# A change to a kernel

A Trainium2 kernel in Tile. Each change is traced through the code before it is run; then its result is given, and at the end why.

## The inputs

From the reference program:

~~~python
D_MODEL = 1024
BATCH = 1
SEQ = 512
DEPTH = 2
GRID_W = 64
Q_BLOCK = 128
ROPE_THETA = 10000.0
EPS = 1e-6
GQA_HEADS = 8
GQA_KV_HEADS = 2
GQA_GROUP = GQA_HEADS // GQA_KV_HEADS
GQA_HEAD_DIM = 64
GQA_WIDTH = GQA_HEADS * GQA_HEAD_DIM
GQA_KV_WIDTH = GQA_KV_HEADS * GQA_HEAD_DIM
MLA_HEADS = 8
MLA_Q_RANK = 256
MLA_KV_RANK = 128
MLA_NOPE_DIM = 64
MLA_ROPE_DIM = 32
MLA_V_DIM = 64
MLA_QK_DIM = MLA_NOPE_DIM + MLA_ROPE_DIM
MLA_WIDTH = MLA_HEADS * MLA_V_DIM
MIX_WIDTH = GQA_WIDTH + MLA_WIDTH
IN_SIZES = (GQA_WIDTH, GQA_KV_WIDTH, GQA_KV_WIDTH, MLA_Q_RANK, MLA_KV_RANK + MLA_ROPE_DIM)
IN_WIDTH = sum(IN_SIZES)
IN_OFFSETS = tuple(int(v) for v in np.cumsum(IN_SIZES)[:-1])
MEM_TOKENS = 256
MEM_HEADS = 4
MEM_HEAD_DIM = 128
MEM_WIDTH = MEM_HEADS * MEM_HEAD_DIM
N_EXPERTS = 16
EXPERT_FF = 512
EC_CAPACITY_FACTOR = 2
CHUNK = 64
D_MIX = D_MODEL
A_WIDTH = D_MIX // 4
A_HEADS = 4
A_HEAD_DIM = A_WIDTH // A_HEADS
A_BLOCK = 128
POOL_WINDOWS = (2, 4, 8, 16)
def setup_inputs(seed=0):
    out = dict(first_inputs(seed))
    for name, value in second_inputs(seed + 1).items():
        if name != "x":
            out[name + "_2"] = value
    return out
def setup_inputs(seed=0):
    import zlib
    import numpy as np
    out = dict(_drawn_inputs(seed))
    spreads = {}
    factors = {'ln_mem': 7.04, 'ln_mem_kv': 4.555, 'a_vnorm_g_2': 4.468, 'conv_b_2': 2.714}
    for name, (base, spread) in spreads.items():
        noise = np.random.default_rng([zlib.crc32(name.encode()), seed]).standard_normal(out[name].shape)
        drawn = base * np.exp(spread * noise) if base else spread * noise
        out[name] = __import__('jax').numpy.asarray(drawn.astype(out[name].dtype))
    for name, factor in factors.items():
        out[name] = (out[name] * factor).astype(out[name].dtype)
    return out
~~~

## The kernel

This version passes the check below. Parts that the changes do not touch are left out, as marked.

~~~python
import heapq
import itertools
import math
from collections import deque
from contextlib import ExitStack, contextmanager
import numpy as np
import concourse.bass as bass
import concourse.tile as tile
from concourse import mybir
F32 = mybir.dt.float32
F32R = mybir.dt.float32r
BF16 = mybir.dt.bfloat16
U32 = mybir.dt.uint32
I32 = mybir.dt.int32
AF = mybir.ActivationFunctionType
ALU = mybir.AluOpType
AX = mybir.AxisListType
P = 128
S = 512
D = 1024
T = S // P
DC = D // P
L = 2
EPS = 1e-6
HALF = 512
NEXP = 16
CAP = 64
UP_STEPS = 11
TAB1 = (("rope_g", (4, 128)), ("rope_m", (4, 64)))
TAB2 = (
    ("rot", (4, 128)), ("kdec", (8,)), ("qdecT", (4, 128)), ("dmat", (2, 4, 128)), ("gam", (4, 64)),
    ("band", (2, 4, 128)), ("bandp", (4, 16)), ("amask", (128,)),
)
PAR2 = (("bwd", (2, 128)), ("bsc", (2,)), ("awsT", (4, 128)), ("abs_", (4,)))
PARTED = 4
QL, KL, NL, RL, RL2 = 2, 2, 4, 4, 2
AHEAD, AHEAD0 = 14, 24
AHEAD1, AHEADM, AHEADR, AHEAD2, AHEADF = 12, 6, 16, 12, 12
ORDERED = mybir.EngineType.Activation, mybir.EngineType.DVE, mybir.EngineType.PE
ATT = (0, 5), (1, 1), (0, 6), (2, 2), (0, 3), (1, 4), (0, 7), (1, 8)
SCALE = "va"
MATT = (0, 0), (1, -1), (0, 0), (1, -1), (0, 0), (1, -1), (0, 0)
ORD_G = ORD_M = ""
DOWN_PARTS = ((0, 8), (8, 8), (16, 6))
def pipeline(tasks):
    todo = []
    seq = 0
    tick = 0
    tasks = iter(tasks)
    more = True
    def step(g, seq):
        r = next(g, g)
        if r is g:
            return
        dt, slot = r if r is not None else (1, -1)
        heapq.heappush(todo, (tick + dt, slot, seq, g))
    while more or todo:
        if more:
            g = next(tasks, None)
            if g is None:
                more = False
            else:
                heapq.heappush(todo, (tick, 0, seq, g))
                seq += 1
        while todo and todo[0][0] <= tick:
            _, _, q, g = heapq.heappop(todo)
            step(g, q)
        tick += 1
def drain(g):
    for _ in g:
        pass
def weights(stages):
    for st in stages:
        name, *l = st.split()
        l = [int(i) for i in l]
        both = name == "layer1"
        if both or name == "mix1":
            yield "wi2", (*l,), 8, 512
            yield "wi0", (*l,), 8, 416
            yield "wi1", (*l,), 8, 256
            yield "wqb", (*l,), 2, 768
            yield "wkvb", (*l,), 1, 1024
            yield "wo", (*l, 0), 4, 1024
            if both:
                yield "wmkv", (*l, 0), 8, 512
                yield "wmkv", (*l, 1), 8, 512
            yield "wo", (*l, 1), 4, 1024
        if both or name == "mem":
            if not both:
                yield "wmkv", (*l, 0), 8, 512
                yield "wmkv", (*l, 1), 8, 512
            yield "wmq", (*l,), 8, 512
            yield "wmo", (*l,), 4, 1024
        if name == "moe":
            for e in range(NEXP + 2):
# ... lines 96 to 114 left out
class Net:
    def __init__(self, tc, ctx, a, stages):
        self.tc, self.nc, self.ctx, self.a = tc, tc.nc, ctx, a
        self.n = 0
        self.cp = ctx.enter_context(tc.tile_pool(name="cp", bufs=1))
        self.up = ctx.enter_context(tc.tile_pool(name="up", bufs=39))
        self.sp = ctx.enter_context(tc.tile_pool(name="sp", bufs=4))
        self.pp = ctx.enter_context(tc.tile_pool(name="pp", bufs=8, space=bass.MemoryType.PSUM))
        nc = self.nc
        self.ident = self.cp.tile([P, P], F32, name="ident", tag="ident")
        nc.sync.dma_start(self.ident, a["ident"])
        self.nh = self.cp.tile([P, 8], F32, name="nh", tag="nh")
        nc.vector.memset(self.nh, -0.5)
        self.ones = self.cp.tile([P, 2], F32, name="ones", tag="ones")
        nc.vector.memset(self.ones, 1.0)
        self.x = [self.cp.tile([P, D], F32, name=f"x{t}", tag=f"x{t}") for t in range(T)]
# ... lines 131 to 133 left out
        for name, idx, C, N in weights(stages):
            key, g = (name, *idx), max(1, 1024 // N)
            self.parts[key] = -(-C // g)
            for c in range(0, C, g):
                n = min(g, C - c)
                self.queue.append((key, a[name][idx][:, c * N : (c + n) * N], n, N))
        self.ahead, self.affT = 12, None
        self.serial, self.count = itertools.count(), {}
    def nm(self, s):
        self.n += 1
        return f"{s}_{self.n}"
    def u(self, dt=F32R, shape=(P, 1024), s="u"):
        return self.up.tile(list(shape), dt, name=self.nm(s), tag="u")
    def ps(self, s="ps"):
        return self.pp.tile([P, HALF], F32, name=self.nm(s), tag="ps")
    def h(self, dt=F32, w=HALF):
        return self.wk.tile([P, HALF], dt, name=self.nm("h"), tag="h", bufs=self.hb)[:, :w]
    def h3(self, n, d, dt=F32):
        return self.h(dt, n * d).rearrange("p (n d) -> p n d", n=n)
    def sm(self, w=1, s="sm", dt=F32):
        return self.sp.tile([P, w], dt, name=self.nm(s), tag=f"sm{w}", bufs=32 if w == 1 else 12 if w < 48 else 2)
    def gain(self, i):
        g = self.u(F32, s="gB")
        self.nc.sync.dma_start(g, self.a["gains"][i : i + 1, :].partition_broadcast(P))
        return g
    def load_table(self, pool, name, src, spec):
        n = sum(math.prod(sh) for _, sh in spec)
        t = pool.tile([P, n], F32, name=self.nm(name), tag=name)
# ... lines 162 to 174 left out
    def in_order(self, *engines):
# ... lines 176 to 180 left out
        for i in self.nc.cur_bb.bb.instructions[start:]:
            if i.engine in last:
                self.tc.add_manual_dep(
# ... lines 184 to 186 left out
            if i.engine in engines:
                last[i.engine] = i.name
    def fetch(self):
        while self.queue and len(self.loaded) < self.ahead:
            key, src, n, N = self.queue.popleft()
            w = self.u(F32, s="w")
            self.nc.sync.dma_start(w[:, : n * N], src)
            self.loaded.append((key, w, n, N))
    def take(self):
        if not self.loaded:
            self.ahead, k = 1, self.ahead
            self.fetch()
            self.ahead = k
        return self.loaded.popleft()
    def parted(self, w, n, N, gain=None):
        hi, lo = self.u(s="wh"), self.u(s="wl")
        src, h, l = [v[:, : n * N] for v in (w, hi, lo)]
        if gain is None:
            self.split(src, h, l)
        else:
            self.nc.scalar.activation(h, src, AF.Copy, scale=gain)
            self.nc.vector.scalar_tensor_tensor(
                out=l, in0=src, scalar=gain, in1=h.bitcast(F32), op0=ALU.mult, op1=ALU.subtract
            )
        return [(hi[:, i * N : (i + 1) * N], lo[:, i * N : (i + 1) * N]) for i in range(n)]
    def part(self, key, out, count=1):
        for _ in range(count):
            k, w, n, N = self.take()
            assert k == key, (k, key)
            g = self.og[:, key[2] * 4 + len(out) :][:, :1] if key[0] == "wo" else None
            out += self.parted(w, n, N, g)
            del w
            self.fetch()
    def weight(self, *key):
        out = []
        self.part(key, out, self.parts[key])
        return out
    def beside(self, tasks, key, out):
        tasks = list(tasks)
        done, n = 0, self.parts[key]
        for i, t in enumerate(tasks):
            yield t
            k = (i + 1) * n // len(tasks)
            self.part(key, out, k - done)
            done = k
    def split(self, src, hi, lo):
        self.nc.scalar.activation(hi, src, AF.Copy)
        self.nc.vector.tensor_sub(lo, src, hi.bitcast(F32))
    def mm3(self, out, lh, rh, first, last):
        mm = self.nc.tensor.matmul
        mm(out, lh[0], rh[0], start=first, stop=False)
        mm(out, lh[0], rh[1], start=False, stop=False)
        mm(out, lh[1], rh[0], start=False, stop=last)
    def dense(self, out, lhs, rhs):
        n = len(rhs)
        for c in range(n):
            self.mm3(out, lhs[c], rhs[c], c == 0, c == n - 1)
    def tr(self, out, in_):
        k = in_.shape[0]
        self.nc.tensor.transpose(out, in_, self.ident[:k, :k])
    def rstd(self, ss, n, scale=1.0):
        nc = self.nc
        m, r = self.sm(n, "ms"), self.sm(n, "rs")
        nc.gpsimd.tensor_scalar(out=m, in0=ss, scalar1=scale, scalar2=EPS, op0=ALU.mult, op1=ALU.add)
        nc.gpsimd.tensor_tensor(out=r, in0=m, in1=self.nh[:, :n], op=ALU.pow)
        return r
    def norm(self, src, gB, out, w=D, sq=None):
        nc = self.nc
        ss = self.sm(1, "ss")
        nc.scalar.activation(out if sq is None else sq, src, AF.Square, accum_out=ss)
        r = self.rstd(ss, 1, 1.0 / w)
        nc.vector.scalar_tensor_tensor(out=out, in0=src, scalar=r, in1=gB, op0=ALU.mult, op1=ALU.mult)
    def norm_rows(self, src, gB):
        h = self.u(F32, s="h")
        self.norm(src, gB, h)
        return h
    def tpose4(self, h, c0):
        pt = self.ps("pt")
        for j in range(4):
            self.tr(pt[:, j * P : (j + 1) * P], h[:, (c0 + j) * P : (c0 + j + 1) * P])
        return pt
    def to_T(self, h):
        hi, lo = self.u(s="hTh"), self.u(s="hTl")
        for b in range(2):
            pt = self.tpose4(h, 4 * b)
            self.split(pt, hi[:, b * HALF : (b + 1) * HALF], lo[:, b * HALF : (b + 1) * HALF])
        return [(hi[:, c * P : (c + 1) * P], lo[:, c * P : (c + 1) * P]) for c in range(DC)]
# ... lines 274 to 286 left out
    def rope(self, out, src, C, Sn, n, d):
        nc = self.nc
        h = d // 2
        t2 = self.h3(n, d)
        def bc(ap, w):
            return ap.unsqueeze(1).broadcast_to([P, n, w])
        nc.vector.tensor_mul(t2[:, :, :h], src[:, :, h:], bc(Sn[:, :h], h))
        nc.vector.tensor_mul(t2[:, :, h:], src[:, :, :h], bc(Sn[:, h:], h))
        nc.vector.tensor_mul(out, src, bc(C, d))
        nc.vector.tensor_add(out, out, t2)
    def head_rms(self, src, out, n, d):
        nc = self.nc
        sq = self.h3(n, d)
        nc.scalar.activation(sq, src, AF.Square)
        ss = self.sm(n, "hss")
        nc.vector.tensor_reduce(out=ss, in_=sq, axis=AX.X, op=ALU.add)
        r = self.rstd(ss, n, 1.0 / d)
        nc.vector.tensor_mul(out, src, r.unsqueeze(2).broadcast_to([P, n, d]))
    def layer1(self, l, parts=("mix", "mem", "route")):
        with self.tc.tile_pool(name=self.nm("l1"), bufs=1) as self.wk:
            self.hb, self.ahead = 10, AHEAD1
            def tasks():
                if "mix" in parts:
                    yield from self.mix1(l, "mem" in parts)
                if "mem" in parts:
                    yield from self.mem(l, "mix" in parts, self.route(l) if "route" in parts else None)
            pipeline(tasks())
    def mix1(self, l, with_mem):
# ... lines 315 to 318 left out
        sg = pool.tile([P, 512], F32, name=self.nm("sg"), tag="sg")
        nc.sync.dma_start(sg, a["small_gains"][l : l + 1, :].partition_broadcast(P))
        self.og = pool.tile([P, 8], F32, name=self.nm("og"), tag="og")
# ... lines 322 to 324 left out
        def t_norm(t):
            h = self.norm_rows(self.x[t], gB)
            yield 3, -1
            hT[t] = self.to_T(h)
        for t in range(T):
            yield t_norm(t)
        rq = pool.tile([P, 4, 128], F32, name=self.nm("rq"), tag="rq")
        rk = pool.tile([P, 4, 128], F32, name=self.nm("rk"), tag="rk")
        def bc4(ap, w):
            return ap.unsqueeze(1).broadcast_to([P, 4, w])
# ... lines 335 to 407 left out
        qT = {}
        def t_q(t, w):
            acc = self.ps()
            self.dense(acc, hT[t], w)
            qn, qr = self.h3(8, 64), self.h3(8, 64)
            self.head_rms(acc.rearrange("p (h d) -> p h d", h=8), qn, 8, 64)
            yield
            self.rope(qr, qn, rq[:, t, :64], rq[:, t, 64:], 8, 64)
            qs = self.u(s="qs")
            qv = qs.rearrange("p (h i d) -> p h i d", h=8, i=2)
            self.split(qr, qv[:, :, 0], qv[:, :, 1])
            yield QL, -1
            q = self.u(s="qT")
            for b in range(2):
                pt = self.tpose4(qs.bitcast(F32), 4 * b)
                if b:
                    nc.scalar.activation(q[:, HALF:], pt, AF.Copy)
                else:
                    nc.vector.tensor_copy(q[:, :HALF], pt)
            qT[t] = q.rearrange("p (h t) -> p h t", h=8)
        w, w0, w1 = self.weight("wi2", l), [], []
        yield from self.beside([t_q(t, w) for t in range(T)], ("wi0", l), w0)
        krT += [self.u(shape=(96, 1024), s="krT") for _ in range(2)]
        yield from self.beside([t_kv(t, w0) for t in range(T)], ("wi1", l), w1)
        for t in range(T):
            yield t_lat(t, w1)
        ssq = [pool.tile([P, 4], F32, name=self.nm("ssq"), tag=f"ssq{i}") for i in range(2)]
        mg = []
        with self.in_order(ORD_G):
            for pr in range(4):
                oT = self.ps("oT")
                for half in range(2):
                    for j in range(2):
                        h = pr * 2 + j
                        pp = {}
                        def scores(sc, t, h=h):
                            nc.tensor.matmul(sc, qT[t][:, h, :], k1v[:, h // 4, :], start=True, stop=False)
                            nc.tensor.matmul(sc, qT[t][:, h, :], k2v[:, h // 4, :], start=False, stop=True)
                        def pv(phv, plv, h=h, j=j, half=half, oT=oT):
                            for c in range(4):
                                lh = [v[:, c, j * 64 : j * 64 + 128] for v in vz[h // 4]]
                                self.mm3(
                                    oT[:, half * 256 : half * 256 + 256], lh, (phv[:, :, c], plv[:, :, c]),
                                    j == 0 and c == 0, j == 1 and c == 3,
                                )
                        def evac(pr=pr, oT=oT):
                            self.head_out(mg, pr, ssq[0], [(slice(0, P), slice(0, P), oT)])
                        for i in range(2):
# ... lines 456 to 472 left out
        def t_vm(t):
            acc = self.ps()
            self.mm3(acc, [c[:, t * P : (t + 1) * P] for c in ckvT], [w_[:, 512:] for w_ in wkv], True, True)
            o = (t % 2) * HALF
            self.split(acc, vm[t // 2][:, o : o + HALF], vm[2 + t // 2][:, o : o + HALF])
            yield
# ... lines 479 to 485 left out
        def t_head(h):
            k = krT[h % 2]
            acc = self.ps("kn")
            self.mm3(acc[:64], [w_[:, h * 64 : (h + 1) * 64] for w_ in wkv], ckvT, True, True)
            self.split(acc[:64], k[:64, :HALF], k[:64, HALF:])
            q = self.u(shape=(96, 1024), s="qmT")
            pt = self.ps("qT")
            for t in range(T):
                self.tr(pt[:96, t * P : (t + 1) * P], qm[t][:, h, :])
            self.split(pt[:96], q[:, :HALF], q[:, HALF:])
            qmT[h] = q
            yield
        def t_wo(m, r, w, t, n):
            ns = slice(n * HALF, (n + 1) * HALF)
            acc = self.ps()
            self.dense(
                acc, [[c[:, t * P : (t + 1) * P] for c in cc] for cc in m], [[w_[:, ns] for w_ in ww] for ww in w]
            )
            nc.vector.scalar_tensor_tensor(
                out=self.x[t][:, ns], in0=acc, scalar=r[:, t : t + 1], in1=self.x[t][:, ns], op0=ALU.mult, op1=ALU.add
            )
            yield
        yield t_head(0)
        r = self.rstd(ssq[0], 4, 1.0 / 512)
        w = self.weight("wo", l, 0)
        for n in range(2):
            for t in range(T):
                yield t_wo(mg, r, w, t, n)
        mg2 = []
        with self.in_order(ORD_M):
            for h in range(8):
                oT = self.ps("oT")
                k = krT[h % 2]
                for half in range(2):
                    pp = {}
                    def scores(sc, t, h=h, k=k):
                        q = qmT[h]
                        self.mm3(
                            sc, (q[:, t * P : (t + 1) * P], q[:, HALF + t * P : HALF + (t + 1) * P]),
                            (k[:, :HALF], k[:, HALF:]), True, True,
                        )
                    def pv(phv, plv, h=h, half=half, oT=oT):
                        for c in range(4):
                            o = (c % 2) * HALF + h * 64
                            lh = [vm[2 * i + c // 2][:, o : o + 64] for i in range(2)]
                            self.mm3(
                                oT[:64, half * 256 : half * 256 + 256], lh, (phv[:, :, c], plv[:, :, c]), c == 0, c == 3
                            )
                    if h % 2 == 0:
                        parts = []
                    def evac(h=h, oT=oT, parts=parts):
                        j = h % 2
                        parts.append((slice(j * 64, j * 64 + 64), slice(0, 64), oT))
                        self.head_out(mg2, h // 2, ssq[1], parts[-1:], j == 0, j == 1)
                    for i in range(2):
                        if half and i == 0 and h < 7:
                            yield t_head(h + 1)
                        yield self.att_tile(
                            lambda sc, t=half * 2 + i, f=scores: f(sc, t), pp, i, pv, evac if half else None
                        )
        w = []
        if with_mem:
            self.ahead = AHEADM
            yield from self.beside(self.mem_norms(l), ("wmkv", l, 0), self.wk_)
            yield from self.beside(self.mem_keys(), ("wmkv", l, 1), self.wv_)
            yield from self.beside(self.mem_values(), ("wo", l, 1), w)
        else:
            self.part(("wo", l, 1), w, 4)
            for _ in range(3):
                yield iter(())
        r = self.rstd(ssq[1], 4, 1.0 / 512)
        tasks = [t_wo(mg2, r, w, t, n) for t in range(T) for n in range(2)]
        if with_mem:
            nts = self.norm_wide_tasks(2 + l)
            yield from self.beside(
                (x for t in range(T) for x in (tasks[2 * t], tasks[2 * t + 1], nts[t])), ("wmq", l), self.wq_
            )
        else:
            yield from tasks
    def att_tile(self, scores, pp, i, pv, evac):
        nc = self.nc
        sc = self.ps("sc")
        scores(sc)
        mx, su, rc = self.sm(1, "mx"), self.sm(1, "su"), self.sm(1, "rc")
        y = iter(ATT)
        yield next(y)
        nc.vector.tensor_reduce(out=mx, in_=sc, axis=AX.X, op=ALU.max, negate=True)
        yield next(y)
        p = self.h()
        nc.scalar.activation(p, sc, AF.Exp, bias=mx, accum_out=su)
        yield next(y)
        nc.vector.reciprocal(rc, su)
        e = SCALE[i]
        if e == "a":
            nc.scalar.activation(p, p, AF.Copy, scale=rc)
        else:
            (nc.vector if e == "v" else nc.gpsimd).tensor_scalar_mul(p, p, rc)
        yield next(y)
        if i == 0:
            pp["t"] = self.u(s="ph"), self.u(s="pl")
        hi, lo = [v[:, i * HALF : (i + 1) * HALF] for v in pp["t"]]
        pt = self.tpose4(p, 0)
        yield next(y)
        nc.scalar.activation(hi, pt, AF.Copy)
        yield next(y)
        nc.vector.tensor_sub(lo, pt, hi.bitcast(F32))
        if i == 1:
            yield next(y)
            pv(*[v.rearrange("p (i c q) -> p i c q", i=2, c=4) for v in pp["t"]])
            if evac:
                yield next(y)
                evac()
    def head_out(self, out, pr, ssq, parts, first=True, last=True):
        nc = self.nc
        if first:
            if pr % 2 == 0:
                hi, lo = self.u(s="mgh"), self.u(s="mgl")
                out.append((hi[:, :HALF], lo[:, :HALF]))
                self.mg_next = (hi[:, HALF:], lo[:, HALF:])
            else:
                out.append(self.mg_next)
            self.sq = self.h()
        h_, l_ = out[pr]
        sq = self.sq
        for dst, src, oT in parts:
            nc.scalar.activation(sq[dst], oT[src], AF.Square)
            self.split(oT[src], h_[dst], l_[dst])
        if last:
            pss = self.ps("pss")
# ... lines 615 to 622 left out
    def norm_wide_tasks(self, gi):
# ... lines 624 to 628 left out
        def t_norm(t):
            ts = slice(t * P, (t + 1) * P)
            h = self.norm_rows(self.x[t], gB)
            yield NL, -1
            for b in range(2):
                pt = self.tpose4(h, 4 * b).rearrange("p (g c t) -> p g c t", g=2, c=2)
                for g in range(2):
                    self.split(pt[:, g], v[0][2 * b + g][:, :, ts], v[1][2 * b + g][:, :, ts])
        return [t_norm(t) for t in range(T)]
    def mem_norms(self, l):
# ... lines 639 to 644 left out
        def t_norm(t):
            m = self.u(F32, s="mem")
            nc.sync.dma_start(m, a["mem"][t])
            h = self.norm_rows(m, gB)
            yield
            for b in range(2):
                pt = self.tpose4(h, 4 * b).rearrange("p (c t) -> p c t", c=4)
                self.split(pt, mv[0][b][:, :, t * P : (t + 1) * P], mv[1][b][:, :, t * P : (t + 1) * P])
        return [t_norm(t) for t in range(2)]
    def mem_keys(self):
        self.mkT = kT = [self.u(s="mkT") for _ in range(2)]
        def t_k(h):
            acc = self.ps()
            hs = slice(h * P, (h + 1) * P)
            self.dense(acc[:, :256], [[w_[:, hs] for w_ in ww] for ww in self.wk_], self.mc)
            self.split(acc[:, :256], kT[0][:, h * 256 : (h + 1) * 256], kT[1][:, h * 256 : (h + 1) * 256])
            yield
        return [t_k(h) for h in range(4)]
    def mem_values(self):
        self.mv = v = [self.u(s="mv") for _ in range(2)]
        def t_v(t):
            acc = self.ps()
            self.dense(acc, [[m[:, t * P : (t + 1) * P] for m in mm] for mm in self.mc], self.wv_)
            self.split(acc, v[0][:, t * HALF : (t + 1) * HALF], v[1][:, t * HALF : (t + 1) * HALF])
            yield
        return [t_v(t) for t in range(2)]
    def mem(self, l, prepared, route):
        nc = self.nc
        if not prepared:
            yield from self.beside(self.mem_norms(l), ("wmkv", l, 0), self.wk_)
            yield from self.beside(self.mem_keys(), ("wmkv", l, 1), self.wv_)
            yield from self.mem_values()
            yield from self.beside(self.norm_wide_tasks(2 + l), ("wmq", l), self.wq_)
        kT, v, hw, w = self.mkT, self.mv, self.hw, self.wq_
        sc_ = 128.0 ** -0.5
        qT = [[self.u(s="mq") for _ in range(2)] for _ in range(2)]
        def t_q(h, g):
            acc = self.ps()
            hs = slice(h * P, (h + 1) * P)
            gs = slice(g * 256, (g + 1) * 256)
            self.dense(acc[:, :256], [[w_[:, hs] for w_ in ww] for ww in w], [[c[:, gs] for c in cc] for cc in hw])
            o = slice((h % 2) * HALF + g * 256, (h % 2) * HALF + (g + 1) * 256)
            qh, ql = qT[0][h // 2][:, o], qT[1][h // 2][:, o]
            nc.scalar.activation(qh, acc[:, :256], AF.Copy, scale=sc_)
            nc.vector.scalar_tensor_tensor(
                out=ql, in0=acc[:, :256], scalar=sc_, in1=qh.bitcast(F32), op0=ALU.mult, op1=ALU.subtract
            )
            yield
        oT = [[self.u(s="mo") for _ in range(2)] for _ in range(2)]
        def t_att(h, g, pp):
            o = (h % 2) * HALF
            kh = [k[:, h * 256 : (h + 1) * 256] for k in kT]
            sc = self.ps("sc")
            for i in range(2):
                q0 = o + (g * 2 + i) * P
                self.mm3(sc[:, i * 256 : (i + 1) * 256], [q[h // 2][:, q0 : q0 + P] for q in qT], kh, True, True)
            scv = sc.rearrange("p (n w) -> p n w", n=2)
            mx, su, rc = self.sm(2, "mx"), self.sm(2, "su"), self.sm(2, "rc")
            y = iter(MATT)
            yield next(y)
            nc.vector.tensor_reduce(out=mx, in_=scv, axis=AX.X, op=ALU.max, negate=True)
            yield next(y)
            p = self.h()
            for i in range(2):
                nc.scalar.activation(
                    p[:, i * 256 : (i + 1) * 256], scv[:, i], AF.Exp, bias=mx[:, i : i + 1], accum_out=su[:, i : i + 1]
                )
            yield next(y)
            nc.vector.reciprocal(rc, su)
            for i in range(2):
                nc.vector.tensor_scalar_mul(p[:, i * 256 : (i + 1) * 256], p[:, i * 256 : (i + 1) * 256], rc[:, i : i + 1])
            yield next(y)
            if g == 0:
                pp["t"] = [self.u(s="ph").rearrange("p (m q) -> p m q", m=2) for _ in range(2)]
            pt = self.ps("pt")
            for m in range(2):
                for i in range(2):
                    d_ = m * 256 + i * P
                    self.tr(pt[:, d_ : d_ + P], p[:, i * 256 + m * P : i * 256 + (m + 1) * P])
            gs = slice(g * 256, (g + 1) * 256)
            yield next(y)
            self.split(pt.rearrange("p (m q) -> p m q", m=2), pp["t"][0][:, :, gs], pp["t"][1][:, :, gs])
            if g:
                yield next(y)
                acc = self.ps("oT")
                for m in range(2):
                    lh = [v_[:, m * HALF + h * P : m * HALF + (h + 1) * P] for v_ in v]
                    self.mm3(acc, lh, (pp["t"][0][:, m], pp["t"][1][:, m]), m == 0, m == 1)
                yield next(y)
                self.split(acc, oT[0][h // 2][:, o : o + HALF], oT[1][h // 2][:, o : o + HALF])
        wo = []
        for h in range(4):
            yield t_q(h, 0)
        yield t_q(0, 1)
        yield t_q(1, 1)
        tasks = []
        for h in range(4):
            pp = {}
            tasks += [t_att(h, g, pp) for g in range(2)]
            if h < 2:
                tasks.append(t_q(h + 2, 1))
        yield from tasks[:6]
        yield from self.beside(tasks[6:], ("wmo", l), wo)
        def products(acc, t, n, heads):
            for h in heads:
                o = (h % 2) * HALF + t * P
                lh = [o_[h // 2][:, o : o + P] for o_ in oT]
                self.mm3(acc, lh, [w_[:, n * HALF : (n + 1) * HALF] for w_ in wo[h]], h == 0, h == 3)
        accs = {}
        def t_o(t, heads):
            for n in range(2):
                if heads[0] == 0:
                    accs[t, n] = self.ps()
                products(accs[t, n], t, n, heads)
                if heads[-1] == 3:
                    ns = slice(n * HALF, (n + 1) * HALF)
                    nc.vector.tensor_add(self.x[t][:, ns], self.x[t][:, ns], accs.pop((t, n)))
            yield
        if route:
            self.ahead = AHEADR
        yield t_o(0, (0, 1, 2))
        yield t_o(1, (0, 1, 2))
        yield iter(())
        for t in range(T):
            self.fetch()
            yield t_o(t, (3,) if t < 2 else (0, 1, 2, 3))
            if route:
                yield route[t]
    def route(self, l):
        nc, a = self.nc, self.a
        gB = self.gain(6 + l)
        wg = self.u(F32, (P, 272), s="wr")
        nc.sync.dma_start(wg[:, :136], a["wr"][l])
        wr = wg[:, 136:264]
        nc.gpsimd.tensor_tensor(
            out=wr.rearrange("p (c e) -> p c e", c=DC), in0=wg[:, :128].rearrange("p (c e) -> p c e", c=DC),
            in1=wg[:, 128:136].unsqueeze(2).broadcast_to([P, DC, NEXP]), op=ALU.mult,
        )
        self.affT = affT = self.u(F32, (48, 1024), s="affT")[:, : S // 2]
        self.hd = hd = self.tc.dram_tile([S, D], F32, name=self.nm("hd"))
        pr = {}
        def t_route(t):
            yield RL, -1
            x, hT = self.x[t], self.u(F32, s="rT")
            for b in range(2):
                pt = self.tpose4(x, 4 * b)
                if b:
                    nc.vector.tensor_copy(hT[:, HALF:], pt)
                else:
                    nc.scalar.activation(hT[:, :HALF], pt, AF.Copy)
            h, ss = self.u(F32, s="h"), self.sm(1, "ss")
            nc.scalar.activation(h, x, AF.Square, accum_out=ss)
            r = self.rstd(ss, 1, 1.0 / D)
            acc = self.ps("lg")
            for c in range(DC):
                nc.tensor.matmul(
                    acc[:, :NEXP], hT[:, c * P : (c + 1) * P], wr[:, c * NEXP : (c + 1) * NEXP],
                    start=c == 0, stop=c == DC - 1,
                )
            yield RL2, -1
            if t < 2:
                pr[t] = self.sm(48, "aff")
                nc.gpsimd.memset(pr[t], 0.0)
            p = pr[t % 2][:, t // 2 * 32 :][:, :NEXP]
            mx, su, rc = self.sm(1, "mx"), self.sm(1, "su"), self.sm(1, "rc")
            nc.vector.tensor_reduce(out=mx, in_=acc[:, :NEXP], axis=AX.X, op=ALU.max, negate=True)
            nc.vector.tensor_mul(mx, mx, r)
            nc.scalar.activation(p, acc[:, :NEXP], AF.Exp, bias=mx, scale=r, accum_out=su)
            nc.vector.reciprocal(rc, su)
            nc.vector.tensor_scalar_mul(p, p, rc)
            if t >= 2:
                yield
                pt = self.ps("at")
                self.tr(pt[:48, :P], pr[t % 2])
                nc.vector.tensor_copy(affT[:, t % 2 * P :][:, :P], pt[:48, :P])
            nc.scalar.activation(h, x, AF.Copy, scale=r)
            nc.gpsimd.tensor_tensor(out=h, in0=h, in1=gB, op=ALU.mult)
            nc.sync.dma_start(hd[t * P : (t + 1) * P, :], h)
        return [t_route(t) for t in range(T)]
    def moe(self, l):
        with self.tc.tile_pool(name=self.nm("moe"), bufs=1) as self.wk:
            self.hb = 6
            self.moe_body(l)
    def moe_body(self, l):
        nc, a, pool = self.nc, self.a, self.wk
        if self.affT is None:
            pipeline(self.route(l))
        affT, hd = self.affT, self.hd
        self.affT = None
        iota = pool.tile([P, S], F32, name=self.nm("iota"), tag="iota")
        nc.sync.dma_start(iota, a["iota"].partition_broadcast(P))
        self.ahead = AHEAD0
        self.fetch()
        val = pool.tile([48, CAP], F32, name=self.nm("val"), tag="val")
        idx = pool.tile([48, CAP], U32, name=self.nm("idx"), tag="idx")
        for r in range(CAP // 8):
            rs = slice(r * 8, r * 8 + 8)
            nc.vector.max(out=val[:, rs], in_=affT)
            nc.vector.max_index(out=idx[:, rs], in_max=val[:, rs], in_values=affT)
            if r < CAP // 8 - 1:
                nc.vector.match_replace(out=affT, in_to_replace=val[:, rs], in_values=affT, imm_value=-1.0)
        vB, iA, iB, m = [pool.tile([NEXP, CAP], F32, name=self.nm("tk"), tag=f"tk{i}") for i in range(4)]
# ... lines 847 to 854 left out
        cols = pool.tile([P, 2, NEXP // 2], F32, name=self.nm("cols"), tag="cols")
# ... lines 856 to 862 left out
        ids = pool.tile([P, NEXP // 2], I32, name=self.nm("ids"), tag="ids")
        nc.vector.tensor_copy(ids, cols[:, 0])
        xg, xT, xf = {}, {}, {}
        def gather(k):
            xg[k] = self.u(F32, s="xg")
            nc.gpsimd.indirect_dma_start(
                out=xg[k], out_offset=None, in_=hd, in_offset=bass.IndirectOffsetOnAxis(ap=ids[:, k : k + 1], axis=0)
            )
        def stacked(src, dst, C=4):
            src = src.rearrange("p (c e s) -> p c e s", c=C, e=2)
            dst = dst.rearrange("p (c b s) -> p c b s", c=C, b=4)
            nc.scalar.activation(dst[:, :, 0:4:3, :], src, AF.Copy)
            nc.vector.tensor_sub(dst[:, :, 1:3, :], src, dst[:, :, 0:4:3, :].bitcast(F32))
        def rows_T(k, b):
            if b == 0:
                xT[k] = [pool.tile([P, 1024], F32R, name=self.nm("xT"), tag="xT", bufs=2)]
                xT[k].append(pool.tile([P, HALF], F32R, name=self.nm("xt"), tag="xt", bufs=2))
                xf[k] = pool.tile([P, 256], F32, name=self.nm("xf"), tag="xf", bufs=2)
            pt = self.tpose4(xg[k], 4 * b)
            def evac():
                if b == 0:
                    stacked(pt, xT[k][0])
                else:
                    nc.scalar.activation(xf[k], pt[:, :256], AF.Copy)
                    stacked(pt[:, 256:], xT[k][1], 2)
# ... lines 888 to 891 left out
        def plain(key):
            return key[-1] == (2 if key[0] == "wgu" else 1)
        def look_ahead():
            while len(ready) < PARTED:
                self.fetch()
                if not self.loaded or self.loaded[0][0][0] not in ("wgu", "wd") or self.loaded[0][0][1] != l:
                    break
                k, w, n, N = self.take()
                i = self.count.get(k, 0)
                self.count[k] = i + 1
                ready.append((k, w if plain((*k, i)) else self.parted(w, n, N)))
                del w
                self.fetch()
        def tiles(*key):
            for _ in range(self.parts[key]):
                look_ahead()
                k, w = ready.popleft()
                assert k == key, (k, key)
                look_ahead()
                yield w
                del w
                clock[0] += 1
                self.ahead = max(AHEAD, self.ahead - clock[0] % 2)
                while todo and todo[0][0] <= clock[0]:
                    heapq.heappop(todo)[2]()
        def later(n, f):
            heapq.heappush(todo, (clock[0] + n, next(self.serial), f))
        def flush():
            while todo:
                heapq.heappop(todo)[2]()
        def sides(e):
            k, o = slice(0, 64), slice(64, 128)
            return (k, o) if e % 2 == 0 else (o, k)
        def halves(e, dst, acc):
            keep, other = sides(e)
            later(1, lambda: nc.scalar.activation(dst[keep], acc[other], AF.Copy))
            later(2, lambda: nc.vector.tensor_add(dst[keep], dst[keep], acc[keep]))
        def product(acc, e, x, w, start, stop):
            keep = sides(e)[0]
            if isinstance(w, tuple):
                for i in range(2):
                    nc.tensor.matmul(acc, x, w[i], start=start and i == 0, stop=stop and i == 1)
            else:
                nc.tensor.matmul(acc[keep], x, w, start=start, stop=stop)
# ... lines 936 to 959 left out
        def hidden(k):
            hid[k] = self.u(s="hid")
            pt = self.tpose4(su[k][1], 0)
            def evac():
                hf[k] = pool.tile([P, P], F32, name=self.nm("hf"), tag="hf", bufs=2)
                nc.scalar.activation(hf[k], pt[:, P : 2 * P], AF.Copy)
                stacked(pt[:, :P], hid[k][:, :256], 1)
                stacked(pt[:, 256:], hid[k][:, HALF:], 2)
# ... lines 968 to 972 left out
        def down(e):
# ... lines 974 to 978 left out
            for c, w in enumerate(tiles("wd", l, e)):
                for n in range(2):
                    ns = slice(n * HALF, (n + 1) * HALF)
                    if isinstance(w, list):
                        x_ = hid[k][:, (c * 2 + p) * P :][:, :P]
# ... lines 984 to 991 left out
        def parts(k):
            ys[k] = [self.u(s="yl"), self.u(s="yh")]
            self.split(yf.pop(k), ys[k][1], ys[k][0])
        def combine(ks, t, n):
            ns = slice(n * HALF, (n + 1) * HALF)
            acc = self.ps("cb")
            for k in ks:
                for i in (1, 0):
                    nc.tensor.matmul(
                        acc, ohT[k][:, t * P : (t + 1) * P], ys[k][i][:, ns],
                        start=k == ks[0] and i == 1, stop=k == ks[-1] and i == 0,
                    )
            later(2, lambda: nc.vector.tensor_add(self.x[t][:, ns], self.x[t][:, ns], acc))
        def combine_later(ks, first, every):
            for i in range(2 * T):
                later(first + i * every, lambda i=i: combine(ks, i // 2, i % 2))
# ... lines 1008 to 1012 left out
        K = NEXP // 2
# ... lines 1014 to 1033 left out
    def mix2(self, l):
        with self.tc.tile_pool(name=self.nm("m2"), bufs=1) as self.wk:
            self.hb, self.ahead = 5, AHEAD2
            pipeline(self.mix2_tasks(l))
    def mix2_tasks(self, l):
# ... lines 1039 to 1047 left out
        gv = pool.tile([P, 768], F32, name=self.nm("gv"), tag="gv")
        nc.sync.dma_start(gv, a["gains2"][l : l + 1, :].partition_broadcast(P))
        gv_a, gv_c = gv[:, :256], gv[:, 256:]
        st = pool.tile([P, 4, 2, 64], F32, name=self.nm("st"), tag="st")
        nc.gpsimd.memset(st, 0.0)
        def half_tiles(s, dt=F32):
            us = [self.u(dt, s=s) for _ in range(2)]
            return [us[t // 2][:, (t % 2) * HALF : (t % 2 + 1) * HALF] for t in range(T)]
        def heads(ap):
            return ap.rearrange("p (h d) -> p h d", h=8)
        hT = {}
        def t_norm(t):
            if l == 0:
                h = self.u(F32, s="f1")
                self.norm(self.x[t], gF, self.x[t], sq=h)
            h = self.norm_rows(self.x[t], gB)
            yield
            hT[t] = self.to_T(h)
        def t_k(t, w, kT, kd):
            acc = self.ps()
            self.dense(acc, hT[t], w)
            kr = self.h3(8, 64)
            self.rope(kr, heads(acc), rot[:, t, :64], rot[:, t, 64:], 8, 64)
            nc.vector.tensor_mul(heads(kd[t]), kr, kdec.unsqueeze(2).broadcast_to([P, 8, 64]))
            yield 1, 1
            nc.scalar.activation(kT[t], self.tpose4(kr.rearrange("p h d -> p (h d)"), 0), AF.Copy)
        def t_q(t, w, qT, qd):
            acc = self.ps()
            self.dense(acc, hT[t], w)
            qr = self.h3(8, 64)
            self.rope(qr, heads(acc), rot[:, t, :64], rot[:, t, 64:], 8, 64)
            yield 1, 1
            nc.scalar.activation(qT[t], self.tpose4(qr.rearrange("p h d -> p (h d)"), 0), AF.Copy, scale=0.125)
            nc.vector.tensor_mul(qd[t], qT[t], qdT_.rearrange("p a t -> p (a t)"))
        def t_v(t, w, v):
            acc = self.ps()
            self.dense(acc, hT[t], w)
            nc.scalar.activation(v[t], acc, AF.Copy)
            yield
# ... lines 1087 to 1134 left out
        def cat(t, c):
            u_, c = (catA, c) if c < 4 else (catB, c - 4)
            return [u_[t][:, i * HALF + c * P : i * HALF + (c + 1) * P] for i in range(2)]
# ... lines 1138 to 1153 left out
            py = self.ps("py")
# ... lines 1155 to 1163 left out
        def t_g(t, w):
            acc = self.ps()
            self.dense(acc, hT[t], w)
            g = self.h()
            nc.scalar.activation(g, acc, AF.Silu)
            nc.vector.tensor_mul(g, g, gv_c)
            nc.vector.tensor_mul(yc[t], yc[t], g)
            yield 1, 1
            catB[t] = self.u(s="catB")
            self.split(self.tpose4(yc[t], 0), catB[t][:, :HALF], catB[t][:, HALF:])
# ... lines 1174 to 1197 left out
        def t_out(t, n, w):
            ns = slice(n * HALF, (n + 1) * HALF)
            acc = self.ps()
            order = (4, 5, 6, 7, 2, 3, 0, 1)
            self.dense(acc, [cat(t, c) for c in order], [w[c] for c in order])
            nc.vector.tensor_add(self.x[t][:, ns], self.x[t][:, ns], acc)
            yield
# ... lines 1205 to 1236 left out
    def ffn(self, l):
        nc, a = self.nc, self.a
        with ExitStack() as ctx:
            pool = ctx.enter_context(self.tc.tile_pool(name=self.nm("ff"), bufs=1))
            self.wk, self.hb, self.ahead = pool, 8, AHEADF
            cw = pool.tile([P, 44, 4], F32, name=self.nm("cw"), tag="cw")
# ... lines 1243 to 1245 left out
            def conv(acc, ch):
                o = self.h()
                nc.scalar.activation(o, acc, AF.Identity, bias=cw[:, ch, 3:4], scale=cw[:, ch, 2:3])
                for k in (1, 0):
                    d_ = 2 - k
                    nc.vector.scalar_tensor_tensor(
                        out=o[:, d_:], in0=acc[:, : S - d_], scalar=cw[:, ch, k : k + 1], in1=o[:, d_:],
                        op0=ALU.mult, op1=ALU.add,
                    )
                return o
# ... lines 1256 to 1279 left out
    def final2(self, out):
        gB = self.gain(13)
        for t in range(T):
            h = self.u(F32, s="fin")
            self.norm(self.x[t], gB, h)
            self.nc.sync.dma_start(out[t * P : (t + 1) * P, :], h)
STAGES = (
# ... lines 1287 to 1304 left out
def _blk(w, C):
    *b, K, N = w.shape
    n = len(b)
    w = w.reshape(*b, C, P, N)
    w = np.moveaxis(w, n, n + 1)
    return w.reshape(*b, P, C * N)
def _tables():
# ... lines 1312 to 1314 left out
    def tiles(v):
        return np.ascontiguousarray(v.reshape(T, P, -1).transpose(1, 0, 2))
    def axial(rot):
        ax = rot // 2
        inv = f(10000.0) ** (-np.arange(0, ax, 2, dtype=f) / f(ax))
        row = np.repeat(np.arange(S // 64, dtype=f), 64)
        col = np.tile(np.arange(64, dtype=f), S // 64)
        ang = np.concatenate([row[:, None] * inv, col[:, None] * inv], -1).astype(f)
        return np.cos(ang), np.sin(ang)
    def swap_tab(c, s):
        return tiles(np.concatenate([c, c, -s, s], -1).astype(f))
# ... lines 1326 to 1398 left out
def kernel(**inputs):
# ... lines 1400 to 1403 left out
    aps = {
        k[3:]: nc.dram_tensor(k, v.shape, mybir.dt.from_np(v.dtype), kind="ExternalInput").ap()
        for k, v in arrays.items()
    }
    out = nc.dram_tensor("out", (S, D), F32, kind="ExternalOutput").ap()
# ... lines 1409 to 1413 left out
~~~

## The check

Each version is built for the chip and then run in the instruction-level simulator with its race detector on. The run must end, and the outputs must be finite and agree with the reference within bounds. A version can fail by a data race, a semaphore race, a deadlock, NaN or inf, wrong values, a read of memory that it has not written, or a refusal by the build. The simulator fills memory that was never written with NaN and refuses most reads of bytes that still belong to an earlier tile. Tile gives a tile its slot at its first write; tiles of one tag take their slots in the order in which the code first writes them, while other ready work may be reordered; a deadlock over slots is found when the kernel is built.

## Change 1, to the kernel above

~~~diff
--- before.py
+++ after.py
@@ -39,6 +39,7 @@
 ORDERED = mybir.EngineType.Activation, mybir.EngineType.DVE, mybir.EngineType.PE
 ATT = (0, 5), (1, 1), (0, 6), (2, 2), (0, 3), (1, 4), (0, 7), (1, 8)
 SCALE = "va"
+MO = 0, 2, 4, 6
 MATT = (0, 0), (1, -1), (0, 0), (1, -1), (0, 0), (1, -1), (0, 0)
 ORD_G = ORD_M = ""
 DOWN_PARTS = ((0, 8), (8, 8), (16, 6))
@@ -691,7 +692,7 @@
             )
             yield
         oT = [[self.u(s="mo") for _ in range(2)] for _ in range(2)]
-        def t_att(h, g, pp):
+        def t_att(h, g):
             o = (h % 2) * HALF
             kh = [k[:, h * 256 : (h + 1) * 256] for k in kT]
             sc = self.ps("sc")
@@ -714,62 +715,48 @@
             for i in range(2):
                 nc.vector.tensor_scalar_mul(p[:, i * 256 : (i + 1) * 256], p[:, i * 256 : (i + 1) * 256], rc[:, i : i + 1])
             yield next(y)
-            if g == 0:
-                pp["t"] = [self.u(s="ph").rearrange("p (m q) -> p m q", m=2) for _ in range(2)]
             pt = self.ps("pt")
             for m in range(2):
                 for i in range(2):
                     d_ = m * 256 + i * P
                     self.tr(pt[:, d_ : d_ + P], p[:, i * 256 + m * P : i * 256 + (m + 1) * P])
-            gs = slice(g * 256, (g + 1) * 256)
             yield next(y)
-            self.split(pt.rearrange("p (m q) -> p m q", m=2), pp["t"][0][:, :, gs], pp["t"][1][:, :, gs])
-            if g:
-                yield next(y)
-                acc = self.ps("oT")
-                for m in range(2):
-                    lh = [v_[:, m * HALF + h * P : m * HALF + (h + 1) * P] for v_ in v]
-                    self.mm3(acc, lh, (pp["t"][0][:, m], pp["t"][1][:, m]), m == 0, m == 1)
-                yield next(y)
-                self.split(acc, oT[0][h // 2][:, o : o + HALF], oT[1][h // 2][:, o : o + HALF])
+            pT = self.u(s="pT")
+            pv = pT[:, :HALF], pT[:, HALF:]
+            self.split(pt, *pv)
+            yield next(y)
+            acc = self.ps("oT")
+            for m in range(2):
+                lh = [v_[:, m * HALF + h * P : m * HALF + (h + 1) * P] for v_ in v]
+                self.mm3(acc[:, :256], lh, [v_[:, m * 256 : (m + 1) * 256] for v_ in pv], m == 0, m == 1)
+            yield next(y)
+            os = slice(o + g * 256, o + (g + 1) * 256)
+            self.split(acc[:, :256], oT[0][h // 2][:, os], oT[1][h // 2][:, os])
         wo = []
-        for h in range(4):
-            yield t_q(h, 0)
-        yield t_q(0, 1)
-        yield t_q(1, 1)
-        tasks = []
-        for h in range(4):
-            pp = {}
-            tasks += [t_att(h, g, pp) for g in range(2)]
-            if h < 2:
-                tasks.append(t_q(h + 2, 1))
-        yield from tasks[:6]
-        yield from self.beside(tasks[6:], ("wmo", l), wo)
-        def products(acc, t, n, heads):
-            for h in heads:
+        def t_o(t, n):
+            acc = self.ps()
+            for h in range(4):
                 o = (h % 2) * HALF + t * P
                 lh = [o_[h // 2][:, o : o + P] for o_ in oT]
                 self.mm3(acc, lh, [w_[:, n * HALF : (n + 1) * HALF] for w_ in wo[h]], h == 0, h == 3)
-        accs = {}
-        def t_o(t, heads):
-            for n in range(2):
-                if heads[0] == 0:
-                    accs[t, n] = self.ps()
-                products(accs[t, n], t, n, heads)
-                if heads[-1] == 3:
-                    ns = slice(n * HALF, (n + 1) * HALF)
-                    nc.vector.tensor_add(self.x[t][:, ns], self.x[t][:, ns], accs.pop((t, n)))
-            yield
+            ns = slice(n * HALF, (n + 1) * HALF)
+            nc.vector.tensor_add(self.x[t][:, ns], self.x[t][:, ns], acc)
+            yield
+        for h in range(4):
+            yield t_q(h, 0)
+        tasks = [f(h, g) for h in range(4) for f, g in ((t_att, 0), (t_q, 1))]
+        yield from self.beside(tasks, ("wmo", l), wo)
         if route:
             self.ahead = AHEADR
-        yield t_o(0, (0, 1, 2))
-        yield t_o(1, (0, 1, 2))
-        yield iter(())
-        for t in range(T):
+        tasks = [t_o(t, n) for t in range(T) for n in range(2)]
+        if route:
+            for t in range(T):
+                tasks.insert(3 * t + 2, route[t])
+        for h in range(4):
+            tasks.insert(MO[h], t_att(h, 1))
+        for t in tasks:
             self.fetch()
-            yield t_o(t, (3,) if t < 2 else (0, 1, 2, 3))
-            if route:
-                yield route[t]
+            yield t
     def route(self, l):
         nc, a = self.nc, self.a
         gB = self.gain(6 + l)
~~~

### Trace

1. The hunks, in order.
- Adds `MO = 0, 2, 4, 6`, insertion indices into a Python list.
- `t_att(h, g, pp)` becomes `t_att(h, g)`.
- The shared `pp["t"]` pair goes. Each (h, g) takes one `pT` tile of tag `u`, runs P·V into `acc[:, :256]` of tag `ps`, and splits into `oT[..][h // 2][:, os]`.
- `products` and `accs` go. `t_o(t, n)` runs all four heads in one step and adds into `self.x[t][:, ns]`.
- First list: `t_att(h, 0)` and `t_q(h, 1)` alternate beside `wmo`. Second list: `t_o`, `route[t]` and `t_att(h, 1)` are merged by `insert`.

2. The `MATT` count. `MATT` has 7 entries. The new `t_att` calls `next(y)` before the max, before the Exp, before the reciprocal, before the transposes, before the `pT` split, before `acc`, and before the `oT` split: 7 calls, for both g. The iterator suffices. The delays are 0, 1, 0, 1, 0, 1, 0. In `pipeline`, a step with dt 0 is pushed at the current tick and popped again in the same `while todo[0][0] <= tick` loop. A `t_att` started at tick s therefore traces:
- s: scores and max, then (1, -1);
- s+1: Exp, reciprocal, scaling, then (1, -1);
- s+2: transposes and `pT` split, then (1, -1);
- s+3, slot -1: P·V matmuls, then (0, 0) pushes it at (s+3, 0, own seq), and the `oT` split follows in tick s+3.
A task started at tick s+3 is pushed as (s+3, 0, larger seq), so the `oT` split is traced before it. A task started at s+1 or s+2 is traced before the `oT` split.

3. The `pT` layout. `pt` holds block `d_ = m * 256 + i * P`, with memory tokens of chunk m on partitions and queries of tile i in columns. `pv = pT[:, :HALF], pT[:, HALF:]` are both [128, 512], and `split` writes both fully. The moving operand `v_[:, m * 256 : (m + 1) * 256]` is [128, 256], `lh` is [128, 128], and the output `acc[:, :256]` fits one bank. The group starts at `m == 0` and stops at `m == 1`, alone in its tile. `pT` is F32R by the default of `u`, as `ph` was. `os` for h = 1, g = 1 is 512 + 256 = 768 to 1024, which are queries 256 to 511 of head 1. `t_o` reads at `(h % 2) * HALF + t * P`, so t = 0, 1 need g = 0 and t = 2, 3 need g = 1. The indices agree. The local name `os` shadows no import.

4. First list and `qT`. Let `t_q(h, 0)` start at ticks a to a+3. The list is att(0,0), q(0,1), att(1,0), q(1,1), att(2,0), q(2,1), att(3,0), q(3,1), at ticks a+4 to a+11. `t_att(h, 0)` reads `q0 = o + (0 or 1) * P`, written by `t_q(h, 0)` in its first step. All `t_q(h, 1)` are traced before the second list begins, so `t_att(h, 1)` finds its queries written. For `wo`: `"wmo", (*l,), 4, 1024` gives g = 1 and 4 parts. `beside` reaches `k = 8 * 4 // 8 = 4` when resumed after the last task, which is before the second list yields. `wo[0..3]` exist by then.

5. The second list with `route` (the default `parts` of `layer1`). Before inserts: o00, o01, o10, o11, o20, o21, o30, o31. Route inserts at 2, 5, 8, 11 give o00, o01, r0, o10, o11, r1, o20, o21, r2, o30, o31, r3. Then the `MO` inserts, in turn:
- at 0: A0, o00, o01, r0, ...
- at 2: A0, o00, A1, o01, r0, ...
- at 4: A0, o00, A1, o01, A2, r0, ...
- at 6: A0, o00, A1, o01, A2, r0, A3, o10, ...
With b = a+12 the ticks are: A0 b, o00 b+1, A1 b+2, o01 b+3, A2 b+4, r0 b+5, A3 b+6, o10 b+7, o11 b+8, r1 b+9, o20 b+10, o21 b+11, r2 b+12, o30 b+13, o31 b+14, r3 b+15.

6. Is every `oT` block written before `t_o` reads it?
- o00 at b+1 reads g = 0 of all heads. The last writer is att(3,0), started at a+10 = b-2. By step 2 its `oT` split is traced at b+1. In that tick the heap holds (b+1, -1, att(3,0)), (b+1, -1, A0) and (b+1, 0, o00). att(3,0) runs its P·V and is pushed as (b+1, 0, its seq). A0 runs its Exp, is pushed by entry 3, (0, 0), at (b+1, 0, seq of A0). Among slot 0 the order is by seq: att(3,0) first, so `self.split(acc[:, :256], oT[0][1][:, 512:768], ...)` precedes o00. The margin is zero ticks, but the order holds.
- o20 at b+10 reads g = 1 of all heads. A3 starts at b+6 and splits at b+9, one tick earlier.
- o10, o11 read columns 128 to 255 of each head, all g = 0, untouched by the later A writes at columns 256 to 511.
Without `route`, the list is A0, o00, A1, o01, A2, o10, A3, o11, o20: A3 at b+6, o20 at b+8, one tick before A3's split at b+9. That would read unwritten bytes. `STAGES` and the call of `layer1` are left out; the printed default passes `"route"`, and `weights` ties the `layer1` stage to mix and mem together.

7. Route against `x`. `t_route(t)` first yields `RL, -1` with RL = 4. r0 reads `x[0]` at b+9, after o00 and o01. r3 reads `x[3]` at b+19, after o31 at b+14. `pr[0]` is made at b+11 (RL2 = 2), before r2 uses it at b+18. `pr[1]` is made at b+15, before r3 uses it at b+21.

8. PSUM slots, 8 in tag `ps`. Each `t_att` holds `sc` over ticks s to s+1, `pt` within s+2 and `acc` within s+3. Attention tasks start every two ticks, so at most two overlap. Each `t_o` and `t_q` tile is written and read within one step. `lg` is held for two ticks and route tasks are three or more ticks apart. The peak is near four long-held tiles, against the four `accs` that the old code kept open. No first write waits on a reader traced eight allocations later.

9. Tag `u`, 39 slots. In the first list: `mkT` 2, `mv` 2, `wq_` 4 parts × 2 = 8, `qT` 4, `oT` 4, `wo` up to 8, `pT` at most 2, raw weights up to `AHEADM` = 6, and `hw`, whose allocation is left out (8 tiles if it comes from `u`, by the `v[..][2 * b + g]` indexing). The route tiles `gB` and `wg` are loaded in `route(l)` before `mem` runs, adding 2. The sum at the end of the list is 2+2+8+4+4+8+2+6+8+2 = 46 if all were live. The change keeps `wq_` and `hw` alive until q(3,1) at a+11, while `wo` parts are split at ticks after tasks 2, 4, 6 and 8. In the old order the last `t_q` came before the `wmo` parts, so `wq_` and `hw` were free by then.

10. Is that excess a cycle? Without the raw weights: at the third `wo` split (k = 3, after q(2,1)), live tiles whose last reader is traced later are `mkT` 2, `mv` 2, `wq_` 8, `hw` 8, `qT` 4, `oT` 4 (the h // 2 = 1 pair first written at a+11, after this point, so 2), `wo` 6, `gB`/`wg` 2, `pT` 1: 35. `fetch` has written 6 raw tiles ahead, of which one is `wmo` part 4 and five are MoE weights with readers far later: 41. That exceeds 39 before q(3,1), the step that releases `wq_` and `hw`. Tiles of one tag are first written in code order, but q(3,1) needs no new `u` slot: `qT[..][1]` was written at t_q(2,0). It needs only a `ps` slot, which follows att(3,0)'s `sc` and att(2,0)'s `pt`, and `pt` frees only through a `pT` write. With 8 banks, q(3,1)'s `acc` can still be granted while two or three banks are held. Work may be reordered, so q(3,1) can run and free 16 slots. The count rests partly on the left-out `hw` allocation.

11. Weighing. Layout, groups, `MATT` and route order close. The riskiest new access is o00 reading `oT[..][1][:, 512:640]` in tick b+1, closed by the heap key `(tick + dt, slot, seq, g)` with `MATT`'s last entry (0, 0). The unwritten read exists only without `route`. Slot pressure on `u` passes 39 for a short stretch, but the releasing `t_q` steps need no new `u` slot, so a slot deadlock is possible and not shown. The forecast is a pass, with deadlock as the main risk.

Verdict before the run: it passes the check (chance of passing: 62 in 100).

### Result

The version deadlocked.

~~~text
DeadlockException: Deadlock detected!
Tile aff_2795_11109 (needed by I-11110, InstMemset from kernel.py::794) is waiting for a slot of tag 'sm48' of pool 'sp' (bufs=2); all of that tag's slots are held by aff_1031_4306, aff_1046_4390.
Tile wl_959_3962 (needed by I-3964, InstTensorTensor from kernel.py::235) is waiting for a slot of tag 'u' of pool 'up' (bufs=39); all of that tag's slots are held by gB_908_3622, hwh_860_3410, hwh_861_3411, hwh_862_3412, hwh_863_3413, hwl_864_3414, hwl_865_3415, hwl_866_3416, hwl_867_3417, mkT_821_3151, mkT_822_3152, mo_916_3635, mo_918_3637, mq_912_3631, mq_913_3632, mq_914_3633, mq_915_3634, mv_841_3324, mv_842_3325, w_876_3458, w_885_3500, w_896_3560, w_907_3620, w_936_3831, w_948_3898, wh_874_3454, wh_883_3496, wh_894_3556, wh_905_3616, wh_934_3827, wh_946_3894, wh_958_3961, wl_875_3455,  [cut]
If the tiles on a line above must be live at the same time, raise bufs= for their tag or give some of them another tag.
  line 1396, in kernel: with tile.TileContext(nc) as tc:
~~~

## Trying a fix

`wl_959` is the low half of the third `wmo` part, split after q(2,1). The `u` line is cut; the code gives its 39 holders: `wq_` 8, `hw` 8, `mkT` 2, `mv` 2, `mq` 4, `mo` 2, `wmo` 5, raw `w` 6, `gB` and likely `wr`. Only q(3,1) frees `hw` and `wq_`. Step 10's escape fails: q(3,1)'s `ps` tile follows att(2,0)'s `oT` bank, whose matmul reads a `pT` queued behind `wl_959`. The `sm48` line follows from this stall. `beside(tasks, ("wmo", l), wo)` over a list ending in q(3,1) set it off. All `wmo` splits must follow that task. `AHEADR` has the same slip: ten more raw tiles before A0 leave one slot for `pT`, so raising it must wait until A3 has started.

~~~diff
--- before.py
+++ after.py
@@ -746,7 +746,6 @@
             yield t_q(h, 0)
         tasks = [f(h, g) for h in range(4) for f, g in ((t_att, 0), (t_q, 1))]
-        yield from self.beside(tasks, ("wmo", l), wo)
-        if route:
-            self.ahead = AHEADR
+        yield from tasks
+        wo += self.weight("wmo", l)
         tasks = [t_o(t, n) for t in range(T) for n in range(2)]
         if route:
@@ -755,5 +754,7 @@
         for h in range(4):
             tasks.insert(MO[h], t_att(h, 1))
-        for t in tasks:
+        for i, t in enumerate(tasks):
+            if route and i > MO[-1]:
+                self.ahead = AHEADR
             self.fetch()
             yield t
~~~

In code order the first list peaks near 37 `u` tiles. The four `wmo` parts then come after the last readers of `wq_` and `hw`, near 28. `AHEADR` takes effect at b+7, after A3's scores free `mkT` and `mq`: 32 tiles plus `pT`, `rT` and `h`, about 36. Every releasing step is traced before the next need. The remaining risks are a left-out holder and the zero-tick order of o00 from step 6, which the patch leaves as it was. Chance of passing: 85 in 100.

The patched version passed the check.

The run confirms that the patch, with both hunks together, cures the deadlock; it was not run on a chip. The patch gives up the overlap of those splits with the first list. "All `wmo` splits must follow that task" says too much: the first two already had slots. Nor "must" `AHEADR` wait: one free slot serves one `pT` at a time, and no run tested that hunk alone. The read that step 6 found without `route` still needs mending.

## Why change 1 failed

The deciding rule comes from the check's description: tiles of one tag are first written in code order. A free bank therefore does not help a releasing step while an earlier tile of its tag waits for a blocked write. Before the change, `yield from tasks[:6]` placed `t_q(3, 1)` ahead of every `wmo` split, so `wq_` and `hw` could free first.

On a chip. The build stops while the instructions are being ordered, so no program exists and nothing reaches a chip.

The trace in hindsight. Step 10 found the overflow, then dismissed it: "It needs only a `ps` slot, which follows att(3,0)'s `sc` and att(2,0)'s `pt`" and "With 8 banks, q(3,1)'s `acc` can still be granted". It left one tile out of the `ps` order. By step 2, att(2,0) runs P·V at a+11 in slot -1, ahead of q(3,1). Step 11 repeated the dismissal: that the releasing `t_q` needs no new `u` slot is true, but it does not let q(3,1) run.

The total of 41 should be 40: no `pT` is live at that split. The six raw tiles are `wmo` parts 3 and 4 and four later weights, not part 4 and five.

The unwritten read that step 6 found without `route` was not what failed. The patched version keeps that order, so it would remain if `layer1` were called with "mem" and without "route".

To carry over. When a reordering pushes a tag's live count past `bufs`, list every earlier first write in each tag that the releasing step allocates from, and check whether any depends on the blocked tile, directly or through a tile of the blocked tag that is queued behind it. A free slot does not help a tile whose predecessor in that tag cannot yet be written.
